# A change to a kernel

A Trainium2 kernel in raw Bass. Each change is traced through the code before it is run; then its result is given, and at the end why.

## The inputs

From the reference program:

~~~python
D_MODEL = 1024
BATCH = 1
SEQ = 512
DEPTH = 2
CHUNK = 64
Q_BLOCK = 128
RMS_EPS = 1e-6
ROPE_THETA = 500000.0
MLA_ROPE_THETA = 10000.0
MACARON_WEIGHT = 0.5
N_MOD = 9
D_FF = 2816
FOX_HEADS = 8
FOX_HD = 64
FOX_GATE_BIAS = 3.0
DSA_HEADS = 8
DSA_HD = 64
DSA_ROT = DSA_HD // 4
IDX_HEADS = 4
IDX_HD = 64
IDX_ROT = IDX_HD // 4
DSA_TOPK_MAX = 256
MLA_HEADS = 8
MLA_NOPE = 128
MLA_ROPE = 64
MLA_V = 128
MLA_Q_LORA = 384
MLA_KV_LORA = 256
MLA_DOWN = MLA_Q_LORA + MLA_KV_LORA + MLA_ROPE
HYB_SIZES = (FOX_HEADS * FOX_HD, FOX_HEADS * FOX_HD, FOX_HEADS * FOX_HD, FOX_HEADS,
             DSA_HEADS * DSA_HD, DSA_HEADS * DSA_HD, DSA_HEADS * DSA_HD,
             IDX_HEADS * IDX_HD, IDX_HEADS, IDX_HD)
HYB_IN = sum(HYB_SIZES)
HYB_OUT = FOX_HEADS * FOX_HD + DSA_HEADS * DSA_HD
N_EVEN = (DEPTH + 1) // 2
N_ODD = DEPTH // 2
D_FF_2 = 4 * D_MODEL
EPS = 1e-6
NEG_BIG = -1e30
M_HEADS = 4
M_DIM = D_MODEL // 16
M_WIDTH = M_HEADS * M_DIM
M_CONV = 4
M_CHUNK = 128
def setup_inputs(seed=0):
    out = dict(first_inputs(seed))
    for name, value in second_inputs(seed + 1).items():
        if name != "x":
            out[name + "_2"] = value
    return out
def setup_inputs(seed=0):
    import zlib
    import numpy as np
    out = dict(_drawn_inputs(seed))
    spreads = {}
    factors = {'norm_g': 5.083,
     'fox_b_f': 3.504,
     'mla_q_norm': 8.0,
     'mla_kv_norm': 8.0,
     'mlstm_norm_g_2': 8.0,
     'diff_q_norm_g_2': 7.515,
     'diff_k_norm_g_2': 7.57,
     'diff_subln_g_2': 4.37,
     'hgrn_lb_param_2': 3.283,
     'hgrn_norm_g_2': 8.0}
    for name, (base, spread) in spreads.items():
        noise = np.random.default_rng([zlib.crc32(name.encode()), seed]).standard_normal(out[name].shape)
        drawn = base * np.exp(spread * noise) if base else spread * noise
        out[name] = __import__('jax').numpy.asarray(drawn.astype(out[name].dtype))
    for name, factor in factors.items():
        out[name] = (out[name] * factor).astype(out[name].dtype)
    return out
~~~

## The kernel

This version passes the check below. Parts that the changes do not touch are left out, as marked.

~~~python
import math
from contextlib import ExitStack
import numpy as np
import concourse.bass as bass
from concourse import mybir
F32 = mybir.dt.float32
F32R = mybir.dt.float32r
I32 = mybir.dt.int32
U32 = mybir.dt.uint32
ALU = mybir.AluOpType
ACT = mybir.ActivationFunctionType
AX = mybir.AxisListType
P = 128
# ... lines 14 to 39 left out
CONSTS = [("ones", P), ("eps", 1), ("invf16", 1), ("invf64", 1), ("ident", P), ("blk64", P), ("rot16", P),
# ... lines 41 to 56 left out
def slab_loop(eng, n, body, chains=(), unroll=RING, peel=None):
# ... lines 58 to 62 left out
    if turns >= 2:
        for ch, per in chains:
            ch.enter(per * unroll)
        with eng.Fori(0, turns) as it:
            for ch, _ in chains:
# ... lines 68 to 70 left out
        for ch, _ in chains:
# ... lines 72 to 126 left out
def build(nc, x, small, consts, consts2, pos, adab, w, out):
    with ExitStack() as ctx:
# ... lines 129 to 185 left out
        LP = [ctx.enter_context(nc.psum_tensor(f"LP{i}", [P, 2, T], F32)) for i in range(2)]
# ... lines 187 to 224 left out
        def cc(name, a=0, n=None):
            t, (o, wd) = (cst, COFF[name]) if name in COFF else (cst2, COFF2[name])
            return t[:, o + a:o + (wd if n is None else a + n)]
# ... lines 228 to 272 left out
        ORDER = ffn_order("gu00", "dn00", FC // 2, 2)
# ... lines 274 to 282 left out
        WIDTH = {name: (n, width, ada) for name, n, width, ada, _ in ORDER}
        CUT = {name for name, _, _, _, two in ORDER if two}
        CUT_SLABS, HIGH_HOME, slabs = [], [], 0
        HIGH_CHUNKS = {"hybo": (FK, FV), "mlao": (0, KN), "wo0": (AQ, AK, HQ, XQ), "wo1": (AQ, AK, HQ, XQ)}
        for name, n, width, _, two in ORDER:
# ... lines 288 to 291 left out
        BESIDE = [name in HIGH_CHUNKS and k < 2 for name, n, _, _, two in ORDER for k in range(n if two else 0)]
# ... lines 293 to 311 left out
        def beside(pl, name):
            n, _, ada = WIDTH[name]
# ... lines 314 to 335 left out
        def _(sp):
# ... lines 337 to 345 left out
            def load_first(slab):
                name, _, width, _, _ = ORDER[0]
# ... lines 348 to 368 left out
            for name, n, width, _, _ in ORDER:
# ... lines 370 to 398 left out
        def _(pe):
            pl = Place(pe, s)
            def mm(o, lhsT, rhs, start=True, stop=True):
                return pe.matmul(o, lhsT=lhsT, rhs=rhs, start=start, stop=stop)
# ... lines 403 to 408 left out
            def linear(name, kind, src, after=None, fresh=None, amid=None):
                n, width, _ = WIDTH[name]
# ... lines 411 to 482 left out
            def fill(n, bank=XB[3]):
                for _ in range(n):
                    mm(bank[:, 0:256], cc("ident"), cc("causal", 0, 256))
            def fill_heads(n, times):
                if times and pl.head + n // NB > 1:
                    pe.wait_ge(s("o_taken"), pl.head + n // NB - 1)
                fill(times, LP[0][:, (pl.head + n // NB) % 2, :])
# ... lines 490 to 494 left out
            def total_sum(filled=0):
# ... lines 496 to 499 left out
                fill(min(filled, 2))
                if pl.wo:
                    pl.got("h_squared", DC - 1)
                    sum_squares(square_home(DC - 2, 0))
                    fill(min(filled, 1))
# ... lines 505 to 508 left out
                fill(min(filled, 2))
# ... lines 510 to 532 left out
            def spread(late=0, filled=0):
                pe.wait_ge(s("rstd_ready"), pl.norm)
                if late == 2:
                    for b in range(NB):
                        mm(XB[3][:, blk(b)], first4[:, b:b + 1].to_broadcast([P, P]), cc("ident"))
                for b in range(NB):
                    last = mm(XB[0][:, blk(b)], root4(b).to_broadcast([P, P]), cc("ident"))
                last.then_inc(s("rstd_spread"), 1)
                fill(filled)
# ... lines 542 to 586 left out
            def diff_attention(l, score, val, beside):
                n_units = DIFF_H * NB
                u0, p0, h0 = 2 * l * n_units, pl.prob, pl.head
                for n in range(n_units + 3):
# ... lines 591 to 593 left out
                            k = 2 * n + m
                            if k >= 3:
                                pe.wait_ge(s("diff_max"), u0 + k - 2)
                            score(hh, m, qb, XB[k % 3]).then_inc(s("diff_scores"), 1)
                    fill_heads(n, {0: 5, 2: 5, 6: 2, 8: 2, 9: 3, 11: 2, 13: 3, 16: 5, 18: 2}.get(n, 0))
                    beside(n)
                    if 0 <= n - 2 < n_units:
                        i, qb = n - 2, (n - 2) % NB
                        if i:
                            pe.wait_ge(s("pt_done"), p0 + i)
                        pe.wait_ge(s("probs_done"), p0 + i + 1)
                        for b in range(qb + 1):
                            last = pe.transpose(XB[3][:, blk(b)], wk[:, 4 + i % 2, blk(b)], cc("ident"))
                        last.then_inc(s("transposed"), 1)
                    if n >= 3:
                        i = n - 3
                        hh, qb = divmod(i, NB)
                        if qb == 0 and h0 + hh >= 2:
                            pe.wait_ge(s("o_taken"), h0 + hh - 1)
                        pe.wait_ge(s("pt_done"), p0 + i + 1)
                        for b in range(qb + 1):
                            last = mm(LP[0][:, (h0 + hh) % 2, blk(qb)], val(hh, b), ET[:, i % 2, blk(b)],
                                      start=b == 0, stop=b == qb)
                        last.then_inc(s("pv_done"), 1)
                pl.prob += n_units
                pl.head += DIFF_H
            def attention(heads, score, val, hd):
                per = P // hd
                n_units = heads * NB
                pe.wait_ge(s("rope_done"), pl.rope)
                u0, p0, h0 = pl.unit, pl.prob, pl.head
                for n in range(n_units + 3):
                    if n < n_units:
                        hh, qb = divmod(n, NB)
                        k = u0 + n
                        if k >= 2:
                            pe.wait_ge(s("smax_done"), k - 1)
                        score(hh, qb, XB[k % 2]).then_inc(s("scores_done"), 1)
                    if 0 <= n - 2 < n_units:
                        i, qb = n - 2, (n - 2) % NB
                        k = p0 + i
                        if k >= 2:
                            pe.wait_ge(s("pt_done"), k - 1)
                        pe.wait_ge(s("probs_done"), k + 1)
                        for b in range(qb + 1):
                            last = pe.transpose(XB[2 + k % 2][:, blk(b)], E[:, k % 4, blk(b)], cc("ident"))
                        last.then_inc(s("transposed"), 1)
                    if n >= 3:
                        i = n - 3
                        hh, qb = divmod(i, NB)
                        k, g = p0 + i, h0 + hh // per
                        if i % (per * NB) == 0 and g >= 2:
                            pe.wait_ge(s("o_taken"), g - 1)
                        if i == 0:
                            pl.groups_taken()
                        pe.wait_ge(s("pt_done"), k + 1)
                        o = LP[0][half(hh) if per == 2 else slice(0, P), g % 2, blk(qb)]
                        for b in range(qb + 1):
                            last = mm(o, val(hh, b), ET[:, k % 2, blk(b)], start=b == 0, stop=b == qb)
                        last.then_inc(s("pv_done"), 1)
                pl.unit += n_units
                pl.prob += n_units
                pl.head += heads // per
            pe.wait_ge(s("cond_ready"), 1)
            for a in range(UP0):
                o = XB[3][:, 2 * a:2 * a + 2]
                if a == UP0 - 1:
                    spread()
                if a in DIRECT:
                    wa = first_ada(pe, a)
                    for f in range(2):
                        for c in range(DC):
                            last = mm(o[:, f:f + 1], wa[:, c * 256 + f * P:c * 256 + f * P + P],
                                      csil[:, c:c + 1], start=c == 0, stop=c == DC - 1)
                else:
                    if a == 1:
                        pe.wait_ge(s("early_in"), 16)
                    pl.got("ada_acc")
                    for f in range(2):
                        last = mm(o[:, f:f + 1], ada_acc[:, f * P:(f + 1) * P], cc("ones", 0, 1))
# ... lines 674 to 679 stand in the diff
            def index_products(first):
                pe.wait_ge(s("rope_done"), 3)
                pe.wait_ge(s("iw_taken"), 1)
                pe.wait_ge(s("cum_ready"), 1)
                for n in range(first, first + 2):
                    qb, i = n // IDX_H + 1, n % IDX_H
                    if n >= 2:
                        pe.wait_ge(s("idx_used"), n - 1)
                    mm(idx_bank(n), big[half(i), IQ + i // 2, blk(qb)],
                       big[half(i), IK, 0:(qb + 1) * P]).then_inc(s("idx_done"), 1)
            def spread_gates(first, banks):
                if first == 0:
                    pl.got("cum_ready")
                    pe.wait_ge(s("rope_done"), pl.rope)
                for i, bank in enumerate(banks):
                    if first + i >= 2:
                        pe.wait_ge(s("cum_taken"), first + i - (1 if first < 4 else 0))
                    mm(bank[:, :], cc("ident")[0:8, first + i:first + i + 1].to_broadcast([8, P]),
                       hyb_row(1)).then_inc(s("cum_spread"), 1)
            def index_and_rope(k):
                if k == 2:
                    rotate((IQ, IQ + 1), cc("rot16"))
                if k == 3:
                    rotate((IK,), cc("rot16"))
                    for b in range(NB):
                        last = mm(XB[3][:, 4 * b:4 * b + 4], big[32:36, GT, blk(b)], cc("ident")[32:36, 32:36])
                    last.then_inc(s("iw_raw"), 1)
                if 4 <= k < 8:
                    rotate((DQ + 2 * k - 8, DQ + 2 * k - 7), cc("rot16"))
                if k >= 5:
                    index_products(2 * (k - 5))
                if k >= 8:
                    spread_gates(2 * k - 16, [XB[1], XB[2]])
            linear("hyb", "fm", src, after=index_and_rope, fresh=fresh)
            linear("hybv", "tm", src, after=lambda k: index_products(10) if k == 0 else None)
            def fox_scores(g, qb, banks):
                W, d = (qb + 1) * P, slice(qb * P, (qb + 1) * P)
                for j in range(2):
                    mm(banks[j][:, 0:W], big[half(j), FQ + g, blk(qb)], big[half(j), FK + g, 0:W], stop=False)
                for j in range(2):
                    mm(banks[j][:, d], cc("ident"), masks[:, P:2 * P], start=False)\
                        .then_inc(s("duo_scores"), 1)
            def dsa_scores(g, qb, banks):
                W = (qb + 1) * P
                for j in range(2):
                    mm(banks[j][:, 0:W], big[half(j), DQ + g, blk(qb)], big[half(j), DK + g, 0:W])\
                        .then_inc(s("duo_scores"), 1)
            def duo_attention(pairs, scores, val, beside=None):
                n_steps = pairs * NB
                for n in range(n_steps + 3):
                    if n < n_steps:
                        k = pl.duo + n
                        if k >= 2:
                            pe.wait_ge(s("duo_max"), 2 * (k - 1))
                        scores(n // NB, n % NB, XB[2 * (k % 2):2 * (k % 2) + 2])
                        if beside:
                            beside(n)
                    if 0 <= n - 2 < n_steps:
                        k, qb = pl.duo + n - 2, (n - 2) % NB
                        if k >= 1:
                            pe.wait_ge(s("duo_pt"), k)
                        pe.wait_ge(s("duo_probs"), 2 * (k + 1))
                        for j in range(2):
                            for b in range(qb + 1):
                                last = pe.transpose(LP[1][:, j, blk(b)], E[:, 2 * (k % 2) + j, blk(b)], cc("ident"))
                        last.then_inc(s("duo_transposed"), 1)
                    if n >= 3:
                        k, (g, qb) = pl.duo + n - 3, divmod(n - 3, NB)
                        if qb == 0 and pl.head + g >= 2:
                            pe.wait_ge(s("o_taken"), pl.head + g - 1)
                        pe.wait_ge(s("duo_pt"), k + 1)
                        pt = sq if k % 2 else ET
                        for b in range(qb + 1):
                            for j in range(2):
                                last = mm(LP[0][half(j), (pl.head + g) % 2, blk(qb)], val(2 * g + j, b),
                                          pt[:, j, blk(b)], start=b == 0, stop=b == qb)
                        last.then_inc(s("pv_duo"), 1)
                pl.duo += n_steps
                pl.head += pairs
            pe.wait_ge(s("rope_done"), pl.rope)
# ... lines 760 to 796 left out
            def latent_spread(i):
# ... lines 798 to 800 left out
                for b in range(NB):
                    last = mm(XB[0][:, blk(b)], latent_root(i, b, 1).to_broadcast([P, P]), cc("ident"))
# ... lines 803 to 838 left out
            for l in range(DEPTH):
# ... lines 840 to 879 left out
                def amid_slab(k):
# ... lines 881 to 888 left out
                    if k == 7:
# ... lines 890 to 892 left out
                        for b in range(NB):
                            last = mm(XB[1][:, 4 * b:4 * b + 4], gate_row(3)[:, blk(b)], cc("ident")[0:4, 0:4])
# ... lines 895 to 953 left out
                def spread_gate_rows(heads):
                    for i, hh in enumerate(heads):
                        last = mm(LP[1][:, i, :], cc("ident")[0:4, hh:hh + 1].to_broadcast([4, P]), gate_row(1))
                    last.then_inc(s("g_ready"), 1)
                def beside_maps(n):
# ... lines 959 to 965 left out
                    if n == 13:
                        pe.wait_ge(s("g_taken"), 2 * l + 2)
                        pl.got("em_rows")
                        for b in range(NB):
                            last = mm(LP[1][:, 0, 4 * b:4 * b + 4], gate_row(0)[:, blk(b)], cc("ident")[0:4, 0:4])
# ... lines 971 to 976 left out
                fill(4, LP[(first + 13) % 2][:, 0, :])
# ... lines 978 to 1001 left out
                def mix_spread(i):
# ... lines 1003 to 1006 left out
                    for b in range(NB):
                        if i < DIFF_H:
                            last = mm(XB[3][:, blk(b)], mix_col(i, b).to_broadcast([P, P]), cc("ident"))
                        for j in range(2) if i >= DIFF_H else ():
                            last = mm(XB[3][half(j), blk(b)], mix_col(2 * i - 4 + j, b).to_broadcast([P, 64]), cc("ident"))
# ... lines 1012 to 1052 left out
                for b in range(NB):
                    last = pe.transpose(XB[2][:, blk(b)], E[:, 0, blk(b)], cc("ident"))
# ... lines 1055 to 1064 left out
                for cp in range(2):
                    for b in range(NB):
                        for j in range(2):
                            last = mm(XB[2 + cp][half(j), blk(b)], mem_col(cp, j, b).to_broadcast([P, 64]), cc("ident"))
# ... lines 1069 to 1083 left out
        def _(act):
# ... lines 1085 to 1507 left out
        def _(gp):
# ... lines 1509 to 1673 left out
        def _(dve):
# ... lines 1675 to 1848 left out
            def second_block_constants():
# ... lines 1850 to 1860 left out
                for r in (0, 32):
                    link(dve.tensor_copy(sel40[r:r + 8, :].rearrange("p (i t) -> p i t", t=64),
                                         cc("ident", r, 8)[r:r + 8, :].unsqueeze(2).to_broadcast([8, 8, 64])))
# ... lines 1864 to 1896 left out
            def ffn(l, j, up, down):
                mod_in(l, j)
                if up == "gu00":
                    link(tt(quads[:, :], cc("ident", 0, 32), cc("ident", 32, 32), ALU.add))
                    link(tt(quads[:, :], quads[:, :], cc("ident", 64, 32), ALU.add))
                    link(tt(quads[:, :], quads[:, :], cc("ident", 96, 32), ALU.add))
# ... lines 1903 to 2484 left out
def _const_table(lam):
# ... lines 2486 to 2493 left out
    put("ident", np.eye(P))
# ... lines 2495 to 2626 left out
~~~

## The check

Each version is built for the chip and then run in the instruction-level simulator with its race detector on. The run must end, and the outputs must be finite and agree with the reference within bounds. A version can fail by a data race, a semaphore race, a deadlock, NaN or inf, wrong values, a read of memory that it has not written, or a refusal by the build. The simulator fills memory that was never written with NaN and refuses most reads of bytes that still belong to an earlier tile. The race detector takes semaphore waits and drains, with what follows from them, as order. Queue order serves between TensorE's matmuls and transposes, except in the row-tile case below; on another engine it does not order a compute instruction's write after an earlier compute instruction's read, whatever the distance. It also counts as data races, when nothing orders them, two engines on one PSUM bank and 32-partition quadrant, reads included; two matmuls from different row tiles of one tiling mode into one bank and quadrant; and two Pool instructions in which different Q7 cores both read or both write the same 16 partitions, the cores being counted from each operand's start partition. A wait on an engine's compute instruction covers its earlier compute instructions. Most reads of SBUF or PSUM bytes last written under another tensor's name are refused, padding included.

## Change 1, to the kernel above

~~~diff
--- before.py
+++ after.py
@@ -674,6 +674,7 @@
                 last.then_inc(s("ada_summed"), 1)
                 if a == 5:
                     total_sum()
+            fill(6, LP[1][:, 1, :])
             ffn("gu00", "dn00")
             pe.wait_ge(s("const_in"), 32)
             src, fresh = norm(u_hi1)
~~~

### Trace

1. There is one hunk. `fill(6, LP[1][:, 1, :])` is added on PE after the `for a in range(UP0)` loop and before `ffn("gu00", "dn00")`. It touches PSUM tensor `LP1`, second half, columns 0 to 255, and reads `cc("ident")` and `cc("causal", 0, 256)`. No semaphore is incremented or waited on.

2. Shape and legality. `LP` is `nc.psum_tensor(f"LP{i}", [P, 2, T], F32)`. `fill` issues `mm(bank[:, 0:256], cc("ident"), cc("causal", 0, 256))`, so 128 partitions by 256 fp32 columns is 1024 bytes, half of a 2 KiB bank. The stationary operand is 128 by 128 and the moving operand 128 by 256. The same helper serves `LP[0][:, ..., :]` and `LP[(first + 13) % 2][:, 0, :]` elsewhere. Form and space are sound.

3. Does the write disturb an accumulation? Each `mm` defaults to `start=True, stop=True`, so it opens and closes its own group. As the Trainium skill's PSUM page states, the first-matmul flag clears the written bits over the bank and quadrants covered. An open group in that bank would be lost, but the insertion is outside every visible group: the `ada` groups are in `XB[3]` and end at `c == DC - 1`, and the spread is in `XB[0]`. The next user of `LP[1]` is inside `ffn`, whose matmul lines are left out; a group starting there with `start=True` would overwrite.

4. Is another engine on that bank now? The visible earlier PE writes before the insertion go to `XB[3]` and `XB[0]`. `total_sum()` at `a == 5` has an unseen home bank. Its result feeds the rstd, and `spread()` at `a == UP0 - 1` begins with `pe.wait_ge(s("rstd_ready"), pl.norm)`, so a read of the sum that leads to the rstd precedes the fill on PE. No visible reader of `LP[1]` is outstanding. PE to PE needs only queue order, with full-array tiles on both sides.

5. Is `ident` in SBUF by then? `spread()` at `a == UP0 - 1` already executes `mm(XB[0][:, blk(b)], root4(b).to_broadcast([P, P]), cc("ident"))`, before the new line on the same queue. Whatever covers that read covers the fill's read of the same columns. This half closes.

6. Is `causal` there too? Before the ada loop PE waits for `cond_ready` 1. Trips of the loop: `a = 1`, if not in `DIRECT`, waits for `early_in` 16 and the non-direct path reads `cc("ones", 0, 1)`; `a = 5` calls `total_sum()` with `filled=0`, so `fill(min(filled, 2))` issues nothing; the last trip calls `spread()` with `filled=0`, so `fill(0)` issues nothing. Thus no visible read of `causal` occurs on PE before the insertion. The constants read so far are `ones` and `ident`, both near the front of `CONSTS`.

7. Which wait covers `causal`? The visible PE wait for the constant table is `pe.wait_ge(s("const_in"), 32)`, which stands after `ffn("gu00", "dn00")`, hence after the new fill. 32 is two DMA completions of 16. The early constants evidently come under another wait, since `ones` and `ident` are used before it. The split of the constant load on SP is left out, so the exact columns of each DMA cannot be read. The place of the wait, directly before `norm(u_hi1)`, fits data first needed from there on: `rot16` and the fills' `causal`.

8. What happens at the fill then? PE waits for nothing between the spread and the six matmuls, and reads 256 columns of `causal` while the DMA that writes them is ordered with PE only by the later `const_in` wait. As the Trainium skill's DMA page says, only the full semaphore count shows that the data has landed, so elapsed time orders nothing. The read and the DMA write are unordered. If the transfer has not landed, the matmul would also read unwritten bytes; the product itself is discarded.

9. Weighing. Bank, shape and accumulation show no fault. The riskiest access is the fill's read of `causal`, ahead of the only visible wait that would order the table's later part. The forecast is a data race in SBUF between the constant DMA and PE. An unwritten read is the second possibility, depending on landing time. The remaining doubt is whether the unseen early load already includes `causal`.

Verdict before the run: it fails with a data race (chance of passing: 27 in 100).

### Result

The version read memory that it had not written, or went out of bounds.

~~~text
RuntimeError: Attempt to read data for sbuf tensor cst_60 (id: 17) accessed memory that's uninitialized
~~~

## Trying a fix

Step 8 names this fault: `cst_60` is likely the table behind `cc`, and the uninitialized columns are likely `causal`, read by `fill(6, LP[1][:, 1, :])` before `const_in` 32. The repair needs operands already loaded; `ident`, read by `spread()`, serves without moving a wait.

~~~diff
--- before.py
+++ after.py
@@ -675,5 +675,6 @@
                 if a == 5:
                     total_sum()
-            fill(6, LP[1][:, 1, :])
+            for _ in range(12):
+                mm(LP[1][:, 1, 0:P], cc("ident"), cc("ident"))
             ffn("gu00", "dn00")
             pe.wait_ge(s("const_in"), 32)
~~~

Twelve matmuls of 128 columns stream as many columns as six of 256, and read only `ident`, which `spread()` has already read on PE. No wait or count changes, so no deadlock is added. The remaining risk is the second half of `LP[1]`: a left-out reader on another engine could still be using that bank, a fault the early stop would have hidden. The printed lines show none, so a pass is likely. Chance of passing: 86 in 100.

The patched version passed the check.

The run confirms that `ident` is loaded by this point and that no check objects to writing `LP[1][:, 1, 0:P]` there. The only read of the table that the patch drops is that of `causal`, so the missing columns were those of `causal`, which the try had called likely. The lines that load them on SP are left out. The patched version was not run on a chip. The patch cures the fault without added order. It gives up only columns 128 to 255 of the target; no other printed place needs mending.

## Why change 1 failed

The rule that decides is the check's ban on reading memory the version has not written; the skill's DMA page adds that only the full completion count shows landed data. Before the change no printed PE line read `causal` ahead of the `const_in` wait. On a chip (not run) the early read would be just as unordered. The next user of `LP[1]` is not printed, so harm to the output is not settled.

The trace in hindsight. Steps 5 to 8 reached the real access, but step 8's "PE waits for nothing between the spread and the six matmuls" does not fit the printed loop: in its last trip `spread()` is followed by `first_ada(pe, a)` or by `pl.got("ada_acc")`, and the second stands where a wait would stand. Neither covered the load of `causal`, as the result shows. The forecast's error is the ranking in step 9, "The forecast is a data race in SBUF between the constant DMA and PE", with the unwritten read put second, "depending on landing time". The unordered read of step 8 can end in either report. Which one comes turns on whether the load has landed, and the printed lines do not settle that: the place of the `const_in` wait gives order, not time. The check section lists an unwritten read as a failure of its own.

Step 7's count holds: 32 is two completions of 16. Step 3's bank reasoning is consistent with the patched version, which writes the first 128 columns of `LP[1][:, 1, :]` at that place. Its sentence "The next user of `LP[1]` is inside `ffn`" has no support in the printed lines.

To carry over. When filler matmuls are moved or added earlier on a queue, check each operand's columns, not just the table's name, against the wait that covers their load. A read that nothing orders after that load is a fault, whether it is reported as an unwritten read, because the data has not landed, or as a race.
